# A change to a kernel

A Trainium2 kernel in raw Bass. Each change is traced through the code before it is run; then its result is given, and at the end why.

## The inputs

From the reference program:

~~~python
D_MODEL = 2048
BATCH = 1
SEQ = 256
DEPTH = 1
N_Q_HEADS = 16
N_KV_HEADS = 4
Q_GROUP = N_Q_HEADS // N_KV_HEADS
HEAD_DIM = 128
WINDOW = 128
BLOCK = 128
ATTN_WIDTH = N_Q_HEADS * HEAD_DIM
KV_WIDTH = N_KV_HEADS * HEAD_DIM
SSM_WIDTH = D_MODEL // 2
SSM_GROUP = 16
SSM_GROUPS = SSM_WIDTH // SSM_GROUP
SSM_STATE = 64
DT_MIN = 1e-3
DT_MAX = 1e-1
PEER_HEADS = 8
N_KEYS = 128
N_EXPERTS = N_KEYS * N_KEYS
PEER_QDIM = 256
PEER_HALF = PEER_QDIM // 2
PEER_TOPK = 16
PEER_TOKEN_BLOCK = 128
RMS_EPS = 1e-6
IN_WIDTH = ATTN_WIDTH + 2 * KV_WIDTH + SSM_WIDTH + 2 * D_MODEL
IN_SPLITS = (ATTN_WIDTH, ATTN_WIDTH + KV_WIDTH, ATTN_WIDTH + 2 * KV_WIDTH,
             ATTN_WIDTH + 2 * KV_WIDTH + SSM_WIDTH,
             ATTN_WIDTH + 2 * KV_WIDTH + SSM_WIDTH + D_MODEL)
DEPTH_2 = 2
GRID_W = 64
CTX_LEN = 256
Q_BLOCK = 128
ROPE_THETA = 10000.0
EPS = 1e-6
ALPHA = (2 * DEPTH_2) ** 0.25
BETA = (8 * DEPTH_2) ** -0.25
N_EVEN = (DEPTH_2 + 1) // 2
N_ODD = DEPTH_2 // 2
def setup_inputs(seed=0):
    out = dict(first_inputs(seed))
    for name, value in second_inputs(seed + 1).items():
        if name != "x":
            out[name + "_2"] = value
    return out
def setup_inputs(seed=0):
    import zlib
    import numpy as np
    out = dict(_drawn_inputs(seed))
    spreads = {}
    factors = {'mix_norm_g': 4.524,
     'q_norm_g': 8.0,
     'k_norm_g': 8.0,
     'attn_sink': 5.251,
     'ssm_a_re': 8.0,
     'ssm_b_re': 3.213,
     'ssm_b_im': 3.174,
     'ssm_c_re': 3.206,
     'ssm_c_im': 3.2,
     'ffn_norm_g': 3.051,
     'ctx_2': 8.0,
     'c_ctx_2': 4.546,
     'b_mod_2': 8.0,
     'a_q_norm_2': 8.0,
     'a_w_qb_2': 8.0,
     'a_kv_norm_2': 8.0,
     'a_w_kvb_2': 4.862,
     'c_w_in_2': 3.08,
     'c_q_norm_2': 8.0,
     'c_k_norm_2': 8.0,
     'c_w_out_2': 2.977}
    for name, (base, spread) in spreads.items():
        noise = np.random.default_rng([zlib.crc32(name.encode()), seed]).standard_normal(out[name].shape)
        drawn = base * np.exp(spread * noise) if base else spread * noise
        out[name] = __import__('jax').numpy.asarray(drawn.astype(out[name].dtype))
    for name, factor in factors.items():
        out[name] = (out[name] * factor).astype(out[name].dtype)
    return out
~~~

## The kernel

This version passes the check below. Parts that the changes do not touch are left out, as marked.

~~~python
from contextlib import ExitStack
import concourse.bass as bass
from concourse import mybir
import numpy as np
F32 = mybir.dt.float32
F32R = mybir.dt.float32r
U32 = mybir.dt.uint32
ALU = mybir.AluOpType
ACT = mybir.ActivationFunctionType
AX = mybir.AxisListType.X
P = 128
T = 256
D = 2048
# ... lines 14 to 27 left out
PHASES = [("u", 8), ("v", 4), ("mix", 136), ("gate", 12), ("glu", 16), ("attno", 16),
          ("wout", 16), ("wq", 16),
          ("down0", 64), ("up0", 64), ("down1", 64), ("up1", 64),
          ("lat", 9), ("conv", 32), ("agate", 8), ("mla0", 4), ("mla1", 3), ("aout", 16),
          ("k1", 4), ("v1", 4), ("q1", 16), ("attn1", 16), ("cout", 16)]
D_, M_ = True, False
SLOTS = [(D_, M_, M_), (M_, M_), (D_, M_), (D_, M_), (M_, M_), (D_, M_), (D_, M_), (M_, M_)]
MIXED = {"mix": [t for slot in SLOTS for t in slot]}
MIX = len(MIXED["mix"])
UNITS = 64
G0, N0, A0 = {}, {}, {}
_g = _n = _a = 0
DENSE_AT = []
for _name, _c in PHASES:
    G0[_name], N0[_name], A0[_name] = _g, _n, _a
    _pat = MIXED.get(_name, [True])
    for _t in range(_c):
# ... lines 45 to 51 stand in the diff
VEC, _v = {}, 0
for _name, _c in [("mix_g", 16), ("qg", 1), ("kg", 1), ("sink", 16), ("ffn_g", 16), ("ssm_re", 64),
                  ("ssm_im", 64), ("ssm_ls", 64), ("ssm_d", 8), ("cvec", 32), ("bmod", 96),
                  ("lng", 32), ("lnb", 32), ("convw", 24), ("aqn", 4), ("akvn", 4), ("cqn", 1),
                  ("ckn", 1), ("slope", 16), ("eps", 1), ("halfpi", 1), ("tab", 32)]:
    VEC[_name] = (_v, _c)
    _v += _c
NVEC = (_v + 7) // 8 * 8
CONST = {}
_v = 0
for _name, _c in [("ident", 128), ("ones", 128), ("iota", 128), ("nd", 512), ("rm", 1024),
                  ("rg", 512), ("perm_m", 128), ("perm_g", 128), ("pick", 8)]:
    CONST[_name] = (_v, _c)
    _v += _c
NCONST = _v
def at(c, i, s):
    return c if i is None or s == 0 else i * s + c
class Tile:
    def __init__(self, phase, j, i=None, per=0, dper=None, acc=1, skip=0):
        self.i, self.gs = i, per
        self.ns = per if dper is None else dper
# ... lines 73 to 76 left out
        self.n0 = N0[phase] + jd
        self.par = self.n0 % 2
        self.a0 = A0[phase] + (4 * jd if phase.startswith("mla") else jd)
# ... lines 80 to 83 left out
    def bank(self):
        return self.a0 % 4
    def bank_free(self):
        return at(self.a0 // 4 + 1, self.i, self.ns // 4)
    def next(self):
        t = Tile.__new__(Tile)
        t.i, t.gs, t.ns, t.n0 = self.i, self.gs, self.ns, self.n0 + 1
        t.g0 = DENSE_AT[t.n0] if t.n0 < NDENSE else None
        t.slot = t.g0 % RING if t.g0 is not None else None
        t.par = t.n0 % 2
# ... lines 94 to 106 left out
class Loop:
# ... lines 108 to 115 left out
    def __exit__(self, *a):
        if a[0] is None:
# ... lines 118 to 121 left out
def build(nc, stream, vecs, consts, x_in, ctx_in, ssm_b, ssm_c, subkeys, out):
    es = ExitStack()
    with es:
        base = (nc.sbuf_base + 31) // 32 * 32
        top = nc.sbuf_usable_end
        mem = {}
        def place(name, shape, dt, off):
            n = int(np.prod(shape[1:])) * 4
            assert base + off + n <= top, (name, off + n, top - base)
            mem[name] = nc.alloc_sbuf_tensor_at(name, shape, dt, offset=base + off)
            return mem[name]
        K = 1024
# ... lines 134 to 141 left out
        Dd = (base + o + 1792 + 768 + 191) // 256 * 256 + 64 - base
# ... lines 143 to 145 left out
        qku = place("qku", [P, 28, T], F32, Dd + 48 * K)
        v_tok = place("v_tok", [P, 2, 512], F32, Dd + 76 * K)
        gates = place("gates", [P, 32, T], F32, Dd + 80 * K)
        TA = Dd + 112 * K
        sq = place("sq", [P, 2, 4, T], F32, TA)
        rs = place("rs", [P, 2, T], F32, TA + 8 * K)
        ht = place("ht", [P, KC, T], F32, Dd + 80 * K)
        sq5 = place("sq5", [P, 5, T], F32, TA)
        rq5 = place("rq5", [P, 5, T], F32, TA + 5 * K)
        sco = place("sco", [P, 2, T], F32, TA + 11 * K)
        prt = place("prt", [P, 2, T], F32, TA + 13 * K)
        st = small[:, 16:32]
        cs = small[:, 32:64].rearrange("p (k s) -> p k s", s=2)
        s5_r, s5_fh, s5_fl, s5_kr, s5_ki = (small[:, 64 + 64 * n:128 + 64 * n] for n in range(5))
        s5w = place("s5w", [P, 14, 64], F32, TA + 10 * K)
        b_st = place("b_st", [P, 2, 2, 2, P], F32, Dd + 4 * K)
        c_out = place("c_out", [P, 2, 8, 3, 32], F32, Dd + 8 * K)
        c_st = place("c_st", [P, 2, 8, 32], F32, Dd + 14 * K)
        rot = place("rot", [P, 3, 2, 16, 16], F32, Dd + 80 * K)
        ph = place("ph", [P, 3, 8, 32], F32, Dd + 86 * K)
# ... lines 166 to 173 stand in the diff
        rt = cst[:, _nd:_nd + 512].rearrange("p (a b c) -> p a b c", a=2, b=16)
        ya_hi = place("ya_hi", [P, 8, T], F32R, Dd)
        ya_lo = place("ya_lo", [P, 8, T], F32R, Dd + 8 * K)
        m_lo = place("m_lo", [P, KC, T], F32R, Dd + 48 * K)
        m_hi = place("m_hi", [P, KC, T], F32R, Dd + 96 * K)
        sg = place("sg", [P, 2, 512], F32, Dd + 68 * K)
        HE = P // 2
        ab = place("ab", [P, HE, T], F32, Dd + 48 * K)
        sk = place("sk", [P, 16, P], F32, Dd + 48 * K)
        kt = place("kt", [P, 3, T], F32, TA)
        ix = place("ix", [P, 2, 3, P], F32, TA + 3 * K)
        sv = place("sv", [P, 2, PH, TOPK], F32, TA + 6 * K)
        qs = place("qs", [P, 4, T], F32, TA + 7 * K)
        tv = place("tv", [P, 2, 16, TOPK], F32, TA + 11 * K)
        ti = place("ti", [P, 2, 16, TOPK], F32, TA + 13 * K)
        vv = place("vv", [P, 4, 2, TOPK], F32, TA + 15 * K)
        ii = place("ii", [P, 4, 2, TOPK], U32, TA + 15 * K + 512)
        mt = place("mt", [P, P], F32, TA + 16 * K)
        cand = place("cand", [P, TOPK, TOPK], F32, TA + 7 * K)
        cand2 = place("cand2", [P, TOPK, TOPK], F32, TA + 8 * K)
        eq = place("eq", [P, 2, TOPK, TOPK], F32, TA + 9 * K)
        oh2 = place("oh2", [P, 2, 8, P], F32, TA + 3 * K)
        oh1 = place("oh1", [P, 2, 8, HE], F32, TA + 11 * K)
        wp_hi = place("wp_hi", [P, 2, T], F32R, TA + 3 * K)
        wp_lo = place("wp_lo", [P, 2, T], F32R, TA + 5 * K)
# ... lines 199 to 216 left out
        qn = place("qn", [P, 4, N2], F32, Dd + 64 * K)
        kn = place("kn", [P, 4, N2], F32, Dd + 72 * K)
        vn = place("vn", [P, 4, N2], F32, Dd + 80 * K)
        mrt = place("mrt", [P, 2, N2], F32, Dd + 88 * K)
        mst = place("mst", [P, 2, 16], F32, Dd + 92 * K)
        qr = place("qr", [P, 4, N2], F32, Dd)
        msc = place("msc", [P, 3, N2], F32, Dd + 8 * K)
        mpt = place("mpt", [P, 3, N2], F32, CT)
        lnm = place("lnm", [P, N2], F32, Dd + 112 * K)
        lnr = place("lnr", [P, 2, N2], F32, Dd + 114 * K)
        lns = place("lns", [P, 2, 4, N2], F32, Dd + 96 * K)
        k1 = place("k1", [P, KVH, N2], F32, Dd + 96 * K)
        v1 = place("v1", [P, 4, N2], F32, Dd + 104 * K)
        q1 = place("q1", [P, HEADS, T], F32, Dd + 112 * K)
        csp = place("csp", [P, KC, 32], F32, Dd)
        mtmp = place("mtmp", [P, 512], F32, Dd + 2 * K)
        modf = mods[:].rearrange("p l m s -> p (l m s)")
        x_save = nc.dram_tensor("x_save", [P, KC, T], F32).ap()
        def xt(a, n=1):
            return XX[:, a:a + n, T:N2]
        def head_slot(n, part):
            return xt(7 * (n % 2) + part)
        SQ, ROOT, REC, NRM, ROT_A, ROT_B = range(6)
        def x_tok(x, k, tt):
            return x[:, k, tt * P:(tt + 1) * P]
        def md(layer, part, k, seq):
            return mods[:, layer, 16 * part + k, seq:seq + 1]
        def mdd(layer, part, k, seq):
            return mods[:, layer, bass.ds(k + 16 * part, 1), seq]
        def V(name, c=0, n=1):
            a = VEC[name][0] + c
            return vec[:, a:a + n]
        def Vd(name, c):
            return vec[:, bass.ds(c + VEC[name][0], 1)]
        def C(name, a=0, b=None):
            s, n = CONST[name]
            return cst[:, s + a:s + (n if b is None else b)]
        banks = es.enter_context(nc.psum_tensor("banks", [P, 8, 512], F32))
        def bank(b, n=512, a=0):
            return banks[:, b, a:a + n]
        sems = {}
        def S(name):
            if name not in sems:
                sems[name] = es.enter_context(nc.semaphore(name))
            return sems[name]
# ... lines 262 to 264 left out
        acc_free = [S(f"acc_free{b}") for b in range(4)]
        HALF = BLK // 2
        def hi_split(act, t):
            if t.g0 is None:
                return
            act.wait_ge(tile_loaded[t.slot], t.loaded())
            if t.n0 >= 2:
                act.wait_ge(mm_done, at(DENSE_AT[t.n0 - 2] + 1, t.i, t.gs))
            for h in range(2):
                s = slice(h * HALF, (h + 1) * HALF)
                act.copy(w_hi[:, t.par, s], ring[:, t.slot, s]).then_inc(hi_done, 1)
        def lo_split(eng, t, h):
            if t.g0 is None:
                return
            eng.wait_ge(hi_done, at(2 * t.n0 + 2 - h, t.i, 2 * t.ns))
            s = slice((1 - h) * HALF, (2 - h) * HALF)
            eng.tensor_tensor(w_lo[:, t.par, s], ring[:, t.slot, s], w_hi[:, t.par, s].bitcast(F32),
                              ALU.subtract).then_inc(lo_done[h], 1)
        def wait_weights(pe, t):
# ... lines 284 to 291 stand in the diff
                    before[k]()
                if k == HALF:
                    pe.wait_ge(lo_done[0], at(t.n0 + 1, t.i, t.ns))
                for w, x in ((w_hi, xh), (w_lo, xh), (w_hi, xl)):
                    m = pe.matmul(bank(b, n), w[:, t.par, k], x(k), start=(k == 0 and w is w_hi and x is xh),
                                  stop=(k == BLK - 1 and x is xl))
            m.then_inc(mm_done, 1)
        def xh1(k): return h_hi[:, k]
        def xl1(k): return h_lo[:, k]
        def xm_hi(k): return m_hi[:, k]
        def xm_lo(k): return m_lo[:, k]
        def mix_at(v, n):
            return sum(len(slot) for slot in SLOTS[:v]) + n
        def dense_slot(c0, v):
            return Tile("mix", MIX * c0 + mix_at(v, 0))
        block = es.enter_context(nc.Block())
# ... lines 308 to 321 left out
        def _(act):
# ... lines 323 to 344 left out
            def split_hi(src, dst, ready, done, n=4, w=4, b0=0):
                for q in range(n):
                    if ready is not None:
                        act.wait_ge(ready, q + 1 + b0)
                    act.copy(dst[:, w * q:w * q + w], src[:, w * q:w * q + w]).then_inc(done, 1)
# ... lines 350 to 362 left out
                if j == 2:
                    act.wait_ge(S("s5_dve"), 1)
                    act.activation(s5_r, s5w[:, 1], ACT.Exp).then_inc(S("s5_act"), 1)
                    act.activation(s5w[:, 6:8], s5w[:, 4:6], ACT.Sin, scale=TURN).then_inc(S("s5_act"), 1)
                if j == 6:
                    tables(0)
            for j in range(4):
                hi_split(act, Tile("v", j).next())
            def mod_out(b):
                act.wait_ge(mm_done, Tile("mix", MIX * (b // 3) + mix_at((1, 4, 7)[b % 3], 1)).done())
                act.copy(mtmp[:], bank(7)).then_inc(S("mod_out"), 1)
            def mod_back(b):
                act.wait_ge(S("mod_turned"), b + 1)
                act.copy(modf[:, 8 * b:8 * b + 8], bank(7, 8)).then_inc(S("mod_read"), 1)
            def mix_out(c0, v):
                t = dense_slot(c0, v)
# ... lines 379 to 388 stand in the diff
            for c0 in range(8):
                if c0 < 7:
                    act.wait_ge(S("bu_done"), 8 * c0 + 1)
                    act.dma_start(b_st[:, 1 - c0 % 2], ssm_b[c0 + 1]).then_inc(S("b_loaded"), 16)
                    act.wait_ge(S("c_made"), c0 + 1)
                    act.dma_start(c_st[:], ssm_c[c0 + 1]).then_inc(S("c_loaded"), 16)
                if c0:
                    mod_back(3 * c0 - 1)
                mix_out(c0, 0)
                hi_split(act, dense_slot(c0, 0).next())
                mod_out(3 * c0)
                mod_back(3 * c0)
                hi_split(act, dense_slot(c0, 2).next())
                if c0:
                    gelu(c0 - 1)
                mix_out(c0, 2)
# ... lines 405 to 416 left out
            act.wait_ge(S("rot_ready"), 2 * UNITS)
            act.dma_start(C("nd"), consts[:, _nd:_nd + 512]).then_inc(S("nd_back"), 16)
            gelu(7)
            def squares(g):
                if g:
                    act.wait_ge(S("norm5_done"), g)
                act.activation(sq5[:, 0], qku[:, 16 + g], ACT.Square)
                act.activation(sq5[:, 1:5], qku[:, 4 * g:4 * g + 4], ACT.Square).then_inc(S("sq5_ready"), 1)
# ... lines 425 to 433 left out
            for j in range(12):
                t = Tile("gate", j)
                hi_split(act, t.next())
                if j == 0:
                    act.wait_ge(S("gelu_done"), 8)
                    for q in range(2):
                        act.copy(ya_hi[:, 4 * q:4 * q + 4], qku[:, 20 + 4 * q:24 + 4 * q])\
                            .then_inc(S("ya_hi_done"), 1)
                act.wait_ge(mm_done, t.done())
                act.activation(gates[:, j], bank(t.bank(), T), ACT.Sigmoid).then_inc(acc_free[t.bank()], 1)
# ... lines 444 to 447 left out
            def o_hi(q):
                act.wait_ge(S("o_ready"), 4 * q + 4)
                act.copy(h_hi[:, 4 * q:4 * q + 4], qku[:, 4 * q:4 * q + 4]).then_inc(S("o_hi_done"), 1)
            for h in range(HEADS):
# ... lines 452 to 459 left out
                act.copy(prt[:], bank(6)).then_inc(S("prt_ready"), 1)
                if h % 2:
# ... lines 462 to 466 left out
                    act.activation(sg[:, h // 2 % 2], bank(t.bank()), ACT.Sigmoid).then_inc(S("sg_ready"), 1)
# ... lines 468 to 472 left out
            for j in range(KC):
                hi_split(act, Tile("attno", j).next())
                act.wait_ge(S("merged_ready"), j + 1)
                act.copy(m_hi[:, j], gates[:, j]).then_inc(S("m_hi_done"), 1)
            def wout_square(j):
                t = Tile("wout", j)
                act.wait_ge(acc_free[t.bank()], t.bank_free() + 1)
# ... lines 480 to 493 left out
            for j in range(16):
# ... lines 495 to 499 left out
                act.copy(qs[:, j % 4], bank(t.bank(), T)).then_inc(acc_free[t.bank()], 1)
# ... lines 501 to 503 left out
            def up_act(half):
                with act.Fori(0, 16, 1) as i:
                    for j in range(4):
                        hi_split(act, Tile(f"up{half}", j, i, 4).next())
# ... lines 508 to 531 left out
            def mixer_in_hi(n, seqs):
                for q in range(4):
                    act.wait_ge(S("hm_ready"), q + 1 + 4 * n)
                    act.copy(h2_hi[:, 4 * q:4 * q + 4], hm[:, 4 * q:4 * q + 4]).then_inc(S("hm_hi"), 1)
# ... lines 536 to 548 left out
            with act.Fori(0, 8, 1) as i:
# ... lines 550 to 554 left out
                act.copy(cvc[:], bank(tc.bank())).then_inc(S("cvc_ready"), 1)
# ... lines 556 to 565 left out
            for q in range(4):
                act.copy(lh[:, 2 * q:2 * q + 2], lat[:, 2 * q:2 * q + 2]).then_inc(S("lh_done"), 1)
            for hh in range(2):
# ... lines 569 to 581 left out
                for j in range(4):
# ... lines 583 to 595 left out
                    for b in range(2):
                        act.copy(mpt[:, b], bank(b)).then_inc(S("mpt_act"), 1)
            def act_out(name, layer, n):
                act.wait_ge(S("mixed"), 1 + layer)
                src = mx if layer == 0 else q1
                for q in range(4):
                    act.copy(h2_hi[:, 4 * q:4 * q + 4, 0:n], src[:, 4 * q:4 * q + 4]).then_inc(S("mx_hi"), 1)
# ... lines 603 to 668 left out
            for h in range(HEADS):
# ... lines 670 to 677 left out
                act.copy(xt(4, 2), bank(6).rearrange("p (a t) -> p a t", a=2)).then_inc(S("h1pt_act"), 1)
# ... lines 679 to 683 left out
        def _(pool):
            def norm_lo(r):
                for q in range(2):
                    c = slice(4 * q, 4 * q + 4)
                    pool.wait_ge(S(f"h_hi_done{r}"), q + 1)
                    pool.tensor_tensor(h_lo[:, c], ht[:, c], h_hi[:, c].bitcast(F32), ALU.subtract)\
# ... lines 690 to 696 left out
            def rotation(u):
# ... lines 698 to 701 left out
                A_ = lambda a: a.unsqueeze(2).to_broadcast([P, 16, 16])
                B_ = lambda a: a.unsqueeze(1).to_broadcast([P, 16, 16])
                if u >= 3:
                    pool.wait_ge(S("pq_ready"), u - 2)
                for f, (p0, p1, p2, p3, op) in enumerate(((ca, cb, sa, sb_, ALU.subtract),
                                                          (sa, cb, ca, sb_, ALU.add))):
# ... lines 708 to 716 left out
            for u in range(UNITS):
# ... lines 718 to 720 left out
                if u + 3 < UNITS:
                    rotation(u + 3)
            for j in range(12):
                lo_split(pool, Tile("gate", j).next(), 0)
# ... lines 725 to 735 left out
            pool.wait_ge(lo_done[1], N0["down0"] + 1)
# ... lines 737 to 743 left out
            def gates_pool(half):
# ... lines 745 to 748 left out
                with pool.Fori(0, 16, 1) as i:
                    for j in range(2):
                        b0 = lambda n: at(2 * 16 * half + j + n, i, 2)
                        ts = bass.ds(i * 16 + 8 * j, 8)
                        gt = kt[:, 2, ts].unsqueeze(2).to_broadcast([P, 8, HE])
# ... lines 754 to 785 left out
        def _(dve):
# ... lines 787 to 796 left out
            def decay():
# ... lines 798 to 801 left out
                L(dve.tensor_scalar(W(8), W(3), MAGIC, MAGIC, ALU.add, ALU.subtract))
                L(dve.tensor_tensor(W(4), W(3), W(8), ALU.subtract))
                L(dve.tensor_scalar(W(9), W(4), 0.25, None, ALU.add))
                L(dve.tensor_scalar(W(8), W(9), MAGIC, MAGIC, ALU.add, ALU.subtract))
                L(dve.tensor_scalar(s5_fh, W(4), MAGIC / 4096, MAGIC / 4096, ALU.add, ALU.subtract))
                L(dve.tensor_tensor(s5_fl, W(4), s5_fh, ALU.subtract))
                dve.tensor_tensor(W(5), W(9), W(8), ALU.subtract).then_inc(S("s5_dve"), 1)
            def gains():
                dve.wait_ge(S("s5_act"), 3)
                L(dve.tensor_tensor(W(8), s5_r, W(7), ALU.mult))
                L(dve.tensor_scalar(W(8), W(8), 1.0, None, ALU.subtract))
# ... lines 813 to 815 left out
                L(dve.tensor_tensor(W(10), W(10), W(11), ALU.add))
# ... lines 817 to 819 left out
                L(dve.tensor_tensor(W(11), W(11), W(12), ALU.add))
# ... lines 821 to 823 left out
                L(dve.tensor_tensor(W(11), W(11), W(12), ALU.subtract))
# ... lines 825 to 832 left out
            def norm_lo(r):
                for q in range(2, 4):
                    c = slice(4 * q, 4 * q + 4)
                    dve.wait_ge(S(f"h_hi_done{r}"), q + 1)
                    dve.tensor_tensor(h_lo[:, c], ht[:, c], h_hi[:, c].bitcast(F32), ALU.subtract)\
# ... lines 838 to 843 left out
            def cols(a, c0):
                return a[:, 8 * c0:8 * c0 + 8].unsqueeze(2).to_broadcast([P, 8, 32])
            def phases_dve(c0):
                if c0:
                    dve.wait_ge(S("tab_ready"), c0)
                tb = TABV.unsqueeze(1).to_broadcast([P, 8, 32])
                fh, fl = cols(s5_fh, c0), cols(s5_fl, c0)
                L(dve.tensor_tensor(ph[:, 0], fh, tb, ALU.mult))
                L(dve.tensor_scalar(ph[:, 1], ph[:, 0], MAGIC, MAGIC, ALU.add, ALU.subtract))
                L(dve.tensor_tensor(ph[:, 0], ph[:, 0], ph[:, 1], ALU.subtract))
                L(dve.tensor_tensor(ph[:, 1], fl, tb, ALU.mult))
                L(dve.tensor_tensor(ph[:, 0], ph[:, 0], ph[:, 1], ALU.add))
                L(dve.tensor_scalar(ph[:, 1], ph[:, 0], 0.25, None, ALU.add))
                for f in range(2):
                    L(dve.tensor_scalar(ph[:, 2], ph[:, f], MAGIC, MAGIC, ALU.add, ALU.subtract))
                    m = dve.tensor_tensor(ph[:, f], ph[:, f], ph[:, 2], ALU.subtract)
# ... lines 860 to 863 left out
            def coeffs_dve(c0):
# ... lines 865 to 872 left out
                L(dve.tensor_tensor(co[:, :, 0], ph[:, 0], ph[:, 1], ALU.subtract))
                L(dve.tensor_tensor(co[:, :, 1], ph[:, 1], ph[:, 0], ALU.subtract))
                L(dve.tensor_tensor(ph[:, 0], c_st[:, 0], ki, ALU.mult))
                L(dve.tensor_tensor(ph[:, 1], c_st[:, 1], kr, ALU.mult))
                L(dve.tensor_tensor(ph[:, 0], ph[:, 0], ph[:, 1], ALU.add))
                dve.tensor_scalar(co[:, :, 2], ph[:, 0], -1.0, None, ALU.mult).then_inc(S("c_made"), 1)
            for j in range(8):
# ... lines 880 to 882 left out
                dve.tensor_scalar(qku[:, 20 + j], bank(t.bank(), T), 1.0, None, ALU.mult)\
# ... lines 884 to 889 left out
                    dve.wait_ge(S("cs_ready"), 1)
                    dve.tensor_copy(csp[:, :, 0:2], cs[:]).then_inc(S("csp_ready"), 1)
                if j == 3:
                    gains()
                if j == 4:
                    dve.wait_ge(S("h_pool"), 2)
                    phases_dve(0)
            for b in range(4):
                dve.wait_ge(acc_free[b], 2)
            dve.sem_inc(S("u_ready"), 1)
            for j in range(4):
                lo_split(dve, Tile("v", j).next(), 1)
                if j == 2:
                    coeffs_dve(0)
            dve.wait_ge(mm_done, Tile("v", 3).done())
            for tt in range(2):
# ... lines 906 to 911 stand in the diff
                r = rot[:, u % 3].rearrange("p f a b -> p f (a b)")
# ... lines 913 to 931 stand in the diff
                dve.wait_ge(S("scanned"), u + 1)
# ... lines 933 to 939 stand in the diff
                dve.wait_ge(S("out_done"), 8 * c0 + 8)
                if c0:
# ... lines 942 to 947 stand in the diff
                c0, v = u // 8, u % 8
                scan(u)
                if v == 1 and c0:
                    y_sum(c0 - 1)
                if u + 1 < UNITS:
                    demod(u + 1)
                remod(u)
                if u + 1 < UNITS:
                    mix_add(u + 1)
                if v in (1, 2, 4, 5, 7):
                    lo_split(dve, dense_slot(c0, (0, 0, 2, 3, 3, 5, 6, 6)[v]).next(), 1)
                if v == 3 and c0 < 7:
                    phases_dve(c0 + 1)
                if v == 6 and c0 < 7:
                    coeffs_dve(c0 + 1)
            y_sum(7)
            def heads_scaled(g):
                dve.wait_ge(S("root5"), g + 1)
                L(dve.reciprocal(rq5[:], rq5[:]))
                dve.scalar_tensor_tensor(qku[:, 16 + g], qku[:, 16 + g], V("kg"), rq5[:, 0], ALU.mult, ALU.mult)
                q = qku[:, 4 * g:4 * g + 4]
                dve.scalar_tensor_tensor(q, q, small[:, 0:1], rq5[:, 1:5], ALU.mult, ALU.mult)\
                    .then_inc(S("qk_ready"), 1)
            for j in range(12):
                lo_split(dve, Tile("gate", j).next(), 1)
                if j == 0:
                    for q in range(2):
                        dve.wait_ge(S("ya_hi_done"), q + 1)
                        dve.tensor_tensor(ya_lo[:, 4 * q:4 * q + 4], qku[:, 20 + 4 * q:24 + 4 * q],
                                          ya_hi[:, 4 * q:4 * q + 4].bitcast(F32), ALU.subtract)\
# ... lines 978 to 980 left out
                if j == 10:
                    dve.wait_ge(S("mod_read"), 24)
                    for layer in range(2):
                        L(dve.tensor_tensor(mods[:, layer], mods[:, layer],
                                            V("bmod", 48 * layer, 48).unsqueeze(2).to_broadcast([P, 48, 2]), ALU.add))
            dve.wait_ge(S("nd_back"), 16)
            def o_read(h):
                dve.wait_ge(S("pv_done"), h + 1)
                dve.tensor_copy(qku[:, h], bank(7, T)).then_inc(S("o_ready"), 1)
            def o_lo(q):
                dve.wait_ge(S("o_hi_done"), q + 1)
                s = slice(4 * q, 4 * q + 4)
                dve.tensor_tensor(h_lo[:, s], qku[:, s], h_hi[:, s].bitcast(F32), ALU.subtract)\
                    .then_inc(S("o_lo_done"), 1)
            for h in range(HEADS):
                t = Tile("glu", h)
                dve.wait_ge(S("scores_done"), h + 1)
                L(dve.scalar_tensor_tensor(sco[:].rearrange("p a t -> p (a t)"), C("nd"), V("slope", h),
                                           bank(4 + h % 2), ALU.mult, ALU.add))
# ... lines 1000 to 1005 left out
                L(dve.tensor_tensor(st[:, 8:10], st[:, 4:6], st[:, 6:8], ALU.add))
# ... lines 1007 to 1011 left out
                if h % 2:
# ... lines 1013 to 1018 left out
                    g = gates[:, 16 + h - 1:16 + h + 1]
# ... lines 1020 to 1026 left out
            def merged_lo(j):
                dve.wait_ge(S("m_hi_done"), j + 1)
                dve.tensor_tensor(m_lo[:, j], gates[:, j], m_hi[:, j].bitcast(F32), ALU.subtract)\
                    .then_inc(S("m_ready"), 1)
            for j in range(KC):
# ... lines 1032 to 1036 left out
                dve.tensor_tensor(gates[:, j], gates[:, j], bank(t.bank(), T), ALU.mult)\
                    .then_inc(acc_free[t.bank()], 1)
                dve.wait_ge(acc_free[t.bank()], t.bank_free() + 1)
                dve.tensor_tensor(gates[:, j], gates[:, j], gates[:, 16 + j], ALU.add).then_inc(S("merged_ready"), 1)
# ... lines 1041 to 1044 left out
            for j in range(KC):
# ... lines 1046 to 1048 left out
                dve.tensor_tensor(X[:, j], X[:, j], bank(t.bank(), T), ALU.add).then_inc(acc_free[t.bank()], 1)
            for b in range(4):
                dve.wait_ge(acc_free[b], 1 + A0["wq"] // 4)
            norm_apply(1, "ffn_g")
            norm_lo(1)
            def top16(vals, idx, src, tmp):
                L(dve.max(vals[:, 0:8], src))
                dve.max_index(idx[:, 0:8], vals[:, 0:8], src)
                L(dve.match_replace(tmp, vals[:, 0:8], src, LOWEST))
# ... lines 1058 to 1074 left out
            io16 = C("iota", 0, TOPK).unsqueeze(1).to_broadcast([P, TOPK, TOPK])
            vals, idx = vv[:, 0, 0], ii[:, 0, 0]
            for i in range(PH):
                for tt in range(2):
                    val1, val2, key1, key2 = (a[:, tt, bass.ds(i * 2 + f, 1), :].rearrange("p a k -> p (a k)")
                                      for a in (tv, ti) for f in range(2))
                    rows = lambda a: a.unsqueeze(2).to_broadcast([P, TOPK, TOPK])
                    cols = lambda a: a.unsqueeze(1).to_broadcast([P, TOPK, TOPK])
                    L(dve.tensor_tensor(cand[:], rows(val1), cols(val2), ALU.add))
# ... lines 1084 to 1087 left out
                    for f, kk in ((0, key1), (1, key2)):
                        L(dve.tensor_tensor(eq[:, f], rows(ii[:, 1 + f, 0]), io16, ALU.is_equal))
                        L(dve.tensor_tensor(eq[:, f], eq[:, f], cols(kk), ALU.mult))
                        L(dve.tensor_reduce(vv[:, 1 + f, 0], eq[:, f], AX, ALU.add))
                    L(dve.tensor_scalar(ix[:, tt, 0:2, bass.ds(i * TOPK, TOPK)], vv[:, 1:3, 0], 1.0, None, ALU.mult))
                    L(dve.tensor_scalar(sv[:, tt, i], vals, vals[:, 0:1], None, ALU.subtract))
            dve.sem_inc(S("sel_shifted"), 1)
            dve.wait_ge(S("sel_exp"), 1)
            L(dve.tensor_reduce(mt[:, 0:16], sv[:].rearrange("p a h k -> p (a h) k"), AX, ALU.add))
            L(dve.reciprocal(mt[:, 16:32], mt[:, 0:16]))
            for tt in range(2):
                L(dve.tensor_tensor(ix[:, tt, 2].rearrange("p (h k) -> p h k", k=TOPK), sv[:, tt],
                                    mt[:, 16 + 8 * tt:24 + 8 * tt].unsqueeze(2).to_broadcast([P, PH, TOPK]), ALU.mult))
            dve.sem_inc(S("ix_ready"), 1)
            dve.wait_ge(lo_done[1], N0["down0"] + 4 * SELECT + 1)
# ... lines 1103 to 1113 left out
            def gates_dve(half):
                dve.wait_ge(S("acts_done"), half + 1)
                dve.wait_ge(acc_free[(A0[f"up{half}"] - 1) % 4], (A0[f"up{half}"] - 1) // 4 + 2)
                cnt = lambda b, i, n: at(2 * 16 * half + b + n, i, 4)
                toks = lambda b, i: slice(8 * b, 8 * b + 8) if i is None else bass.ds(i * 32 + 8 * b, 8)
                def onehots(b, i):
                    dve.wait_ge(S("gate_mm"), cnt(b, i, 1))
                    key1 = kt[:, 0, toks(b, i)].unsqueeze(2).to_broadcast([P, 8, HE])
                    io = C("iota", half * HE, half * HE + HE).unsqueeze(1).to_broadcast([P, 8, HE])
                    dve.tensor_tensor(oh1[:, b % 2], key1, io, ALU.is_equal).then_inc(S("oh1_eq"), 1)
                    key2 = kt[:, 1, toks(b, i)].unsqueeze(2).to_broadcast([P, 8, P])
                    io = C("iota").unsqueeze(1).to_broadcast([P, 8, P])
# ... lines 1126 to 1142 left out
            def up_dve(half):
                with Loop(dve, 16, {}) as i:
                    for j in range(4):
                        t = Tile(f"up{half}", j, i, 4)
                        e = lambda n: at(64 * half + j + n, i, 4)
                        dve.wait_ge(mm_done, at(G0[f"up{half}"] + j - 1, i, 4))
# ... lines 1149 to 1151 left out
                        dve.tensor_tensor(wp_lo[:, j % 2], ab[:, i * 4 + j], wp_hi[:, j % 2].bitcast(F32),
                                          ALU.subtract).then_inc(S("wp_ready"), 1)
                        lo_split(dve, t.next(), 1)
                dve.wait_ge(mm_done, G0[f"up{half}"] + 64)
                for b in range(8):
                    x = X[:, 2 * b:2 * b + 2]
                    dve.tensor_tensor(x, x, bank(b).rearrange("p (a t) -> p a t", a=2), ALU.add)\
# ... lines 1159 to 1167 left out
            for layer in range(2):
                L(dve.tensor_scalar(mods[:, layer, 16:32], mods[:, layer, 16:32], 1.0, None, ALU.add))
            dve.wait_ge(S("ctx_loaded"), 16)
            def mixer_in(n, xs):
                for q in range(4):
                    for k in range(4 * q, 4 * q + 4):
                        for s_ in range(2):
                            m = dve.tensor_scalar(hm[:, k, s_ * T:(s_ + 1) * T], xs(k, s_), md(n, 1, k, s_),
                                                  md(n, 0, k, s_), ALU.mult, ALU.add)
                    m.then_inc(S("hm_ready"), 1)
                for q in range(4):
                    s_ = slice(4 * q, 4 * q + 4)
                    dve.wait_ge(S("hm_hi"), q + 1 + 4 * n)
                    dve.tensor_tensor(h2_lo[:, s_], hm[:, s_], h2_hi[:, s_].bitcast(F32), ALU.subtract)\
# ... lines 1182 to 1191 left out
            def rotate(x, swapped, tabs, a, n, scratch):
                L(dve.tensor_tensor(scratch, swapped, C(tabs, a, a + n), ALU.mult))
                L(dve.tensor_tensor(x, x, C(tabs, 0, n), ALU.mult))
                L(dve.tensor_tensor(x, x, scratch, ALU.add))
# ... lines 1196 to 1206 left out
            with Loop(dve, 8, {chain: 6}) as i:
# ... lines 1208 to 1220 left out
                L(dve.scalar_tensor_tensor(a, cvu[:, :, 4:4 + T], w(1), a, ALU.mult, ALU.add))
                L(dve.scalar_tensor_tensor(a, cvu[:, :, 5:5 + T], w(2), a, ALU.mult, ALU.add))
# ... lines 1223 to 1232 left out
            for q in range(4):
                dve.wait_ge(S("lh_done"), q + 1)
                s_ = slice(2 * q, 2 * q + 2)
                dve.tensor_tensor(ll[:, s_], lat[:, s_], lh[:, s_].bitcast(F32), ALU.subtract)\
# ... lines 1237 to 1277 left out
            def dve_out(name, layer, n):
                src = mx if layer == 0 else q1
                for q in range(4):
                    dve.wait_ge(S("mx_hi"), q + 1 + 4 * layer)
                    s_ = slice(4 * q, 4 * q + 4)
                    dve.tensor_tensor(h2_lo[:, s_, 0:n], src[:, s_], h2_hi[:, s_, 0:n].bitcast(F32), ALU.subtract)\
                        .then_inc(S("mx_ready"), 1)
                dve.wait_ge(S("xx_scaled"), 4 + 4 * layer)
                def step(j, i, k):
# ... lines 1287 to 1289 left out
                    for s_ in range(n // T):
                        x = XX[:, k, s_ * T:(s_ + 1) * T]
                        gcol = md(layer, 2, k, s_) if i is None else mdd(layer, 2, k, s_)
                        m = dve.scalar_tensor_tensor(x, bank(t.bank(), T, s_ * T), gcol, x, ALU.mult, ALU.add)
# ... lines 1294 to 1300 left out
                for b in range(4):
                    e = A0[name] + 16 - 4 + b
# ... lines 1303 to 1305 left out
                for q in range(4):
                    x = XX[:, 4 * q:4 * q + 4, 0:n]
                    dve.tensor_tensor(x, x, lnm[:, 0:n].unsqueeze(1).to_broadcast([P, 4, n]), ALU.subtract)\
# ... lines 1309 to 1311 left out
                for q in range(4):
# ... lines 1313 to 1316 left out
                    for k in range(4 * q, 4 * q + 4):
                        x = XX[:, k, 0:n]
                        m = dve.tensor_scalar(x, x, V("lnb", 16 * layer + k), None, ALU.add)
# ... lines 1320 to 1338 left out
            def rope_dve(nrm, swapped, a, b, final):
                L(dve.tensor_tensor(a, swapped, C("rg", T, 2 * T), ALU.mult))
                L(dve.tensor_tensor(b, nrm, C("rg", 0, T), ALU.mult))
                return dve.tensor_tensor(final, a, b, ALU.add)
# ... lines 1343 to 1386 left out
                for b in range(2):
                    dve.wait_ge(S("h1sc_done"), 2 * h + b + 1)
                    dve.tensor_reduce(st[:, b:b + 1], bank(4 + b), AX, ALU.max, negate=True)\
                        .then_inc(S("h1max_ready"), 1)
                if h:
                    att_out(h - 1)
                dve.wait_ge(S("h1exp_done"), 2 * h + 2)
                L(dve.reciprocal(st[:, 8:10], st[:, 4:6]))
                for b in range(2):
                    m = dve.tensor_scalar(xt(2 * b, 2), xt(2 * b, 2), st[:, 8 + b:9 + b], None, ALU.mult)
                m.then_inc(S("h1pr_ready"), 1)
                if h + 1 < HEADS:
                    lo_split(dve, Tile("attn1", h + 1).next(), 1)
                dve.wait_ge(S("h1tr_done"), h + 1)
                dve.tensor_copy(xt(6, 2), bank(7).rearrange("p (a t) -> p a t", a=2)).then_inc(S("h1pt_dve"), 1)
            att_out(HEADS - 1)
            dve.wait_ge(S("att_read"), HEADS)
            dve.sem_inc(S("mixed"), 1)
            dve_out("cout", 1, T)
        @block.tensor
        def _(pe):
            pe.wait_ge(S("in_ready"), 32)
            for q in range(4):
                pe.wait_ge(S("sq_ready0"), q + 1)
                for k in range(4):
                    m = pe.matmul(bank(6, T), C("ones"), sq[:, q % 2, k], start=(q + k == 0), stop=(q + k == 6))
                m.then_inc(S("sum_done0"), 1)
            def h_waits(r):
                return {0: lambda: pe.wait_ge(S("h_pool"), 2 * r + 1), 4: lambda: pe.wait_ge(S("h_pool"), 2 * r + 2),
                        8: lambda: pe.wait_ge(S("h_dve"), 2 * r + 1), 12: lambda: pe.wait_ge(S("h_dve"), 2 * r + 2)}
            for j in range(8):
                dense(pe, Tile("u", j), xh1, xl1, before={} if j else h_waits(0))
            def bu(u):
                c0, v = u // 8, u % 8
                if v == 0:
                    pe.wait_ge(S("b_loaded"), 16 * (c0 + 1))
                if u >= 2:
                    pe.wait_ge(S("bu_free"), u - 1)
                j, d = v // 2, v % 2
                s_ = slice(32 * j, 32 * j + 32)
                for f in range(2):
                    m = pe.matmul(bank(4 + u % 2, T, f * T), b_st[s_, c0 % 2, d, f], qku[s_, 20 + c0],
                                  start=True, stop=True)
                m.then_inc(S("bu_done"), 1)
            for j in range(4):
                t = Tile("v", j)
                wait_weights(pe, t)
                for tt in range(2):
                    o = Tile("v", tt)
                    if j == 0:
                        pe.wait_ge(acc_free[o.bank()], o.bank_free())
# ... lines 1438 to 1458 left out
            def ssm_out(u):
                c0, v = u // 8, u % 8
                j = v // 2
                pe.wait_ge(S("pq_ready"), u + 1)
                if v == 0 and c0:
                    pe.wait_ge(S("y_ready"), c0)
                for n, (sel, f, z) in enumerate(((0, 0, 0), (2, 0, 1), (2, 1, 0), (1, 1, 1))):
                    m = pe.matmul(banks[32 * j:32 * j + 32, 6, 0:T], c_out[:, c0 % 2, v, sel], pq[:, u % 2, f, z],
                                  start=(v % 2 == 0 and n == 0), stop=(v % 2 == 1 and n == 3))
                m.then_inc(S("out_done"), 1)
            pe.wait_ge(S("csp_ready"), 1)
            q = 0
            for u in range(UNITS):
                c0, v = u // 8, u % 8
                if u + 1 < UNITS:
                    bu(u + 1)
                if v in (0, 2, 5) and q:
                    mod_turn(q // 4 - 1)
# ... lines 1477 to 1493 stand in the diff
                        pe.wait_ge(S("root5"), j // 2)
                    for a in range(2):
                        pe.matmul(bank(4 + a), C("ones"), sq5[:, 1 + 2 * a:3 + 2 * a], start=True, stop=True)
                    pe.matmul(bank(6, T), C("ones"), sq5[:, 0], start=True, stop=True).then_inc(S("norm5_done"), 1)
            def scores(h):
                if h == 0:
                    pe.wait_ge(S("qk_ready"), 4)
                for b in range(2):
                    m = pe.matmul(bank(4 + h % 2, T, b * T), qku[:, h, b * P:(b + 1) * P], qku[:, 16 + h // GROUP],
                                  start=True, stop=True)
                m.then_inc(S("scores_done"), 1)
            def probs_turn(h):
                pe.wait_ge(S("prb_ready"), h + 1)
                for kc in range(2):
                    for b in range(2):
# ... lines 1509 to 1520 left out
            for h in range(HEADS):
                t = Tile("glu", h)
                wait_weights(pe, t)
                pe.wait_ge(acc_free[t.bank()], t.bank_free())
# ... lines 1525 to 1540 left out
            for j in range(KC):
                dense(pe, Tile("attno", j), xh1, xl1, before={4 * n: o_wait(n + 1) for n in range(4)} if j == 0 else {})
# ... lines 1543 to 1546 left out
            for j in range(KC):
                dense(pe, Tile("wout", j), xm_hi, xm_lo,
# ... lines 1549 to 1553 left out
            def sub_scores(j):
                t = Tile("wq", j)
                pe.wait_ge(acc_free[t.bank()], t.bank_free() + 1)
# ... lines 1557 to 1562 left out
            for j in range(16):
                dense(pe, Tile("wq", j), xh1, xl1, before={} if j else h_waits(1))
# ... lines 1565 to 1569 left out
            with pe.Fori(0, 16, 1) as i:
                for j in range(4):
                    dense(pe, Tile("down0", j, i, 4), xh1, xl1)
# ... lines 1573 to 1589 left out
            def up_pe(half):
                pe.wait_ge(S("gates_in"), 32 * (half + 1))
                for b in range(4):
                    a = A0[f"up{half}"] + b
                    pe.wait_ge(acc_free[a % 4], a // 4 + 1)
                def tile(j, i, first):
                    t = Tile(f"up{half}", j, i, 4, skip=0 if first else 4)
# ... lines 1597 to 1612 left out
            with pe.Fori(0, 16, 1) as i:
                for j in range(4):
                    dense(pe, Tile("down1", j, i, 4), xh1, xl1)
# ... lines 1616 to 1621 left out
            for j in range(9):
                dense(pe, Tile("lat", j), xh2, xl2, N2)
# ... lines 1624 to 1629 left out
            with pe.Fori(0, 8, 1) as i:
                for j in range(4):
                    dense(pe, Tile("conv", j, i, 4), xh2, xl2, N2)
            with pe.Fori(0, 2, 1) as i:
                for j in range(4):
                    dense(pe, Tile("agate", j, i, 4), xh2, xl2, N2)
# ... lines 1636 to 1700 left out
            def pe_out(name, layer, n):
                pe.wait_ge(S("mx_ready"), 4 + 4 * layer)
                xh, xl = (lambda k: h2_hi[:, k, 0:n]), (lambda k: h2_lo[:, k, 0:n])
                with pe.Fori(0, 4 if layer == 0 else 3, 1) as i:
                    for j in range(4):
                        dense(pe, Tile(name, j, i, 4), xh, xl, n)
                if layer:
                    for j in range(4):
                        dense(pe, Tile(name, 12 + j), xh, xl, n)
# ... lines 1710 to 1720 left out
            for j in range(4):
                dense(pe, Tile("k1", j), xh2, xl2, N2)
            def v1_tile(j):
                t = Tile("v1", j)
                wait_weights(pe, t)
                for tt in range(4):
                    o = Tile("v1", tt)
                    if j == 0:
                        pe.wait_ge(acc_free[o.bank()], o.bank_free())
# ... lines 1730 to 1755 left out
            for h in range(HEADS):
                dense(pe, Tile("q1", h), xh, xl)
# ... lines 1758 to 1769 left out
            dense(pe, Tile("attn1", 0), xh, xl)
# ... lines 1771 to 1773 left out
            for h in range(HEADS):
                if h + 1 < HEADS:
                    dense(pe, Tile("attn1", h + 1), xh, xl)
# ... lines 1777 to 1793 left out
def lay_out(inp):
    f = np.float32
    A = {k: np.asarray(v) for k, v in inp.items()}
# ... lines 1797 to 1811 left out
    parts += [np.stack([next(d) if p else next(q) for p in 8 * MIXED["mix"]]), w[32:44]]
# ... lines 1813 to 1816 left out
    up = A["peer_up"][0].reshape(P, P, D)
    parts += [down[0:64], up[0:64], down[64:], up[64:]]
# ... lines 1819 to 1922 left out
~~~

## The check

Each version is built for the chip and then run in the instruction-level simulator with its race detector on. The run must end, and the outputs must be finite and agree with the reference within bounds. A version can fail by a data race, a semaphore race, a deadlock, NaN or inf, wrong values, a read of memory that it has not written, or a refusal by the build. The simulator fills memory that was never written with NaN and refuses most reads of bytes that still belong to an earlier tile.

## Change 1, to the kernel above

~~~diff
--- before.py
+++ after.py
@@ -45,7 +45,7 @@
         if _pat[_t % len(_pat)]:
             DENSE_AT.append(_g)
             _n += 1
-            if not _name.startswith("up"):
+            if not _name.startswith("up") and _name != "mix":
                 _a += 4 if _name.startswith("mla") else 1
         _g += 1
 NTILES, NDENSE = _g, _n
@@ -166,8 +166,7 @@
         tab0 = place("tab0", [P, 2, 8, 32], F32, Dd + 89 * K)
         us2 = place("us2", [P, T], F32, Dd + 91 * K)
         pq = place("pq", [P, 2, 2, 2, T], F32, TA)
-        td = place("td", [P, 2, 2, T], F32, TA + 8 * K)
-        scn = place("scn", [P, 2, T], F32, TA + 12 * K)
+        td = place("td", [P, 2, T], F32, TA + 8 * K)
         tab1 = place("tab1", [P, 2, 8, 32], F32, TA + 14 * K)
         tab = [tab0, tab1]
         _nd = CONST["nd"][0]
@@ -284,8 +283,9 @@
             for h in range(2):
                 pe.wait_ge(lo_done[h], at(t.n0 + 1, t.i, t.ns))
         def dense(pe, t, xh, xl, n=T, b=None, before={}):
-            b = t.bank() if b is None else b
-            pe.wait_ge(acc_free[b], t.bank_free())
+            if b is None:
+                b = t.bank()
+                pe.wait_ge(acc_free[b], t.bank_free())
             pe.wait_ge(lo_done[1], at(t.n0 + 1, t.i, t.ns))
             for k in range(BLK):
                 if k in before:
@@ -379,10 +379,10 @@
                 d = 5 * c0 + (0, 2, 3, 5, 6).index(v)
                 act.wait_ge(mm_done, t.done())
                 if d < 20:
-                    m = act.copy(qku[:, d], bank(t.bank(), T))
+                    m = act.copy(qku[:, d], bank(d % 2, T))
                 else:
-                    m = act.activation(gates[:, d - 8], bank(t.bank(), T), ACT.Sigmoid)
-                m.then_inc(acc_free[t.bank()], 1)
+                    m = act.activation(gates[:, d - 8], bank(d % 2, T), ACT.Sigmoid)
+                m.then_inc(S("mix_read"), 1)
             def gelu(c0):
                 act.wait_ge(S("y_ready"), c0 + 1)
                 act.activation(qku[:, 20 + c0], us2[:], ACT.Gelu).then_inc(S("gelu_done"), 1)
@@ -906,6 +906,8 @@
                 t = Tile("v", tt)
                 dve.tensor_copy(v_tok[:, tt], bank(t.bank())).then_inc(acc_free[t.bank()], 1)
                 dve.sem_inc(acc_free[Tile("v", 2 + tt).bank()], 1)
+            crossed = bank(2).rearrange("p (z t) -> p z t", z=2)
+            scanned = bank(3).rearrange("p (z t) -> p z t", z=2)
             def turned(u, a):
                 return a[:, :, ::-1] if u % 2 else a
             def demod(u):
@@ -913,19 +915,19 @@
                 dve.wait_ge(S("rot_ready"), 2 * (u + 1))
                 dve.wait_ge(S("bu_done"), u + 1)
                 src = turned(u, bank(4 + u % 2).rearrange("p (f t) -> p f t", f=2))
-                dve.tensor_tensor(td[:, 1], src, r[:, 1:2].to_broadcast([P, 2, T]), ALU.mult)
+                dve.tensor_tensor(td[:], src, r[:, 0:1].to_broadcast([P, 2, T]), ALU.mult)
                 if u:
                     dve.wait_ge(S("scanned"), u)
-                dve.tensor_tensor(td[:, 0], src, r[:, 0:1].to_broadcast([P, 2, T]), ALU.mult).then_inc(S("bu_free"), 1)
+                dve.tensor_tensor(crossed, src, r[:, 1:2].to_broadcast([P, 2, T]), ALU.mult).then_inc(S("bu_free"), 1)
             def mix_add(u):
                 dve.wait_ge(S("bu_free"), u + 1)
-                dve.tensor_tensor(td[:, 0, 0], td[:, 0, 0], td[:, 1, 1], ALU.add)
-                dve.tensor_tensor(td[:, 0, 1], td[:, 0, 1], td[:, 1, 0], ALU.subtract).then_inc(S("td_ready"), 1)
+                dve.tensor_tensor(crossed[:, 1], td[:, 0], crossed[:, 1], ALU.add)
+                dve.tensor_tensor(crossed[:, 0], td[:, 1], crossed[:, 0], ALU.subtract).then_inc(S("td_ready"), 1)
             def scan(u):
                 dve.wait_ge(S("td_ready"), u + 1)
                 dec = s5_r[:, u:u + 1].to_broadcast([P, T])
                 for z in range(2):
-                    m = dve.tensor_tensor_scan(scn[:, z], dec, td[:, 0, z], 0.0, ALU.mult, ALU.add)
+                    m = dve.tensor_tensor_scan(scanned[:, z], dec, crossed[:, 1 - z], 0.0, ALU.mult, ALU.add)
                 m.then_inc(S("scanned"), 1)
             def remod(u):
                 r = rot[:, u % 3].rearrange("p f a b -> p f (a b)")
@@ -933,7 +935,7 @@
                 if u >= 2:
                     dve.wait_ge(S("out_done"), u - 1)
                 for f in range(2):
-                    m = dve.tensor_tensor(turned(u, pq[:, u % 2, f]), scn[:], r[:, f:f + 1].to_broadcast([P, 2, T]),
+                    m = dve.tensor_tensor(turned(u, pq[:, u % 2, f]), scanned, r[:, f:f + 1].to_broadcast([P, 2, T]),
                                           ALU.mult)
                 m.then_inc(S("pq_ready"), 1)
             def y_sum(c0):
@@ -942,6 +944,8 @@
                     dve.wait_ge(S("gelu_done"), c0)
                 dve.scalar_tensor_tensor(us2[:], qku[:, 20 + c0], V("ssm_d", c0), bank(6, T), ALU.mult, ALU.add)\
                     .then_inc(S("y_ready"), 1)
+            for b in (2, 3):
+                dve.wait_ge(acc_free[b], A0["gate"] // 4 + 1)
             demod(0)
             mix_add(0)
             for u in range(UNITS):
@@ -1477,17 +1481,23 @@
                 for n, is_dense in enumerate(SLOTS[v]):
                     t = Tile("mix", MIX * c0 + mix_at(v, n))
                     if is_dense:
-                        dense(pe, t, xh1, xl1)
+                        d = t.n0 - N0["mix"]
+                        if d < 2:
+                            pe.wait_ge(acc_free[d], A0["gate"] // 4 + 1)
+                        else:
+                            pe.wait_ge(S("mix_read"), d - 1)
+                        dense(pe, t, xh1, xl1, b=d % 2)
                     else:
                         mod_tile(t, q)
                         q += 1
                 if u:
                     ssm_out(u - 1)
             mod_turn(23)
+            pe.wait_ge(S("mix_read"), 40)
             for j in range(12):
+                if j == 2:
+                    ssm_out(UNITS - 1)
                 dense(pe, Tile("gate", j), xh1, xl1)
-                if j == 0:
-                    ssm_out(UNITS - 1)
                 if j % 2 == 1 and j < 8:
                     pe.wait_ge(S("sq5_ready"), j // 2 + 1)
                     if j > 1:
~~~

### Trace

1. The hunks in order.
- Phase table: "mix" tiles no longer advance `_a`, so `A0` of every later phase falls.
- Placement: `td` shrinks to [P, 2, T], and `scn` goes.
- `dense`: with an explicit `b` it no longer waits on `acc_free`.
- `mix_out` (ACT): reads `bank(d % 2, T)` and increments `mix_read`.
- DVE names: `crossed` is bank 2 and `scanned` is bank 3, each seen as [P, 2, 256].
- `demod`, `mix_add`, `scan`, `remod`: the `crossed` products and the scan results move to PSUM.
- DVE: two waits on `acc_free[2]` and `acc_free[3]` come before `demod(0)`.
- PE: mix tiles alternate banks 0 and 1 under `mix_read`; a wait for `mix_read` 40 comes before gate; `ssm_out(UNITS - 1)` moves from after gate tile 0 to before gate tile 2.

2. Bank numbering. `SLOTS` holds five dense entries per group (v = 0, 2, 3, 5, 6), so mix has 40 dense tiles. `A0["mix"]` is 8 + 4 = 12 before and after. The new `A0["gate"]` is 12 and the old one was 52. Since 40 is a multiple of 4, every later tile keeps its bank. Its count falls by 10, exactly the ten releases per bank that `mix_out` no longer gives. This closes.

3. Are the new waits for `A0["gate"] // 4 + 1` = 4 reachable? In the old version mix tiles 0..3 had a0 = 12..15, banks 0..3, and `dense` waited on `bank_free()` = 12 // 4 + 1 = 4. The same value was reached after v on all four banks. The u loop's literal wait of 2 looks one lower than this formula suggests, but the old mix waits show that 4 is reached. PE for d = 0, 1 and DVE for banks 2, 3 therefore wait on a met value. It includes the DVE reads of u tiles 6 and 7 and the `sem_inc` for v. This closes.

4. Mix tiles on two banks. For d ≥ 2 PE waits `mix_read >= d - 1`. Tile 2 needs 1 (tile 0 read), tile 20 needs 19 (tile 18 read), tile 39 needs 38 (tile 37 read). ACT is the only incrementer, and the Trainium skill gives ScalarE as strict FIFO, so the count names the tile. Could two buffers stall PE where four did not? In the printed part ACT issues `hi_split` of tile d + 1 after `mix_out` of tile d - 1: `mix_out(c0, 0)`, then `hi_split(act, dense_slot(c0, 0).next())`, then `hi_split(act, dense_slot(c0, 2).next())`, then `mix_out(c0, 2)`. A dense tile there already depended on the read two tiles back. Lines 405 to 416 with the remaining calls are left out, so the same order is not shown for v = 3, 5, 6. No stall appears in the printed lines.

5. The DVE arithmetic. `td[z]` is src_z times r0, and `crossed[z]` is src_z times r1. `crossed[:, 1]` becomes src0·r0 + src1·r1, the old z = 0. `crossed[:, 0]` becomes src1·r0 − src0·r1, the old z = 1. The scan reads `crossed[:, 1 - z]`, so z = 0 takes plane 1. The values match.

6. Operand legality. The Trainium skill's PSUM page allows a VectorE instruction at most one tensor input from PSUM. `demod` has the bu bank and `rot`. `mix_add` has `td` and `crossed`. `scan` has `s5_r` and `crossed`. `remod` has `scanned` and `rot`. Each has one PSUM input, and the outputs in PSUM are F32. This closes.

7. Reuse of the new buffers. `demod(u + 1)` overwrites `crossed` after `wait_ge(S("scanned"), u + 1)`, so the scan of u has read it. `td` is overwritten after `scan(u)` waited on `td_ready` u + 1. `scan(u + 1)` writes bank 3 after its wait for `td_ready` u + 2, which `mix_add(u + 1)` gives behind `remod(u)` on the DVE queue. During mix the printed uses are PE mix in banks 0/1, bu in 4/5, ssm in 6 and mod in 7, so banks 2/3 belong to DVE alone. This closes.

8. Entering gate. Gate tiles 0 and 1 use banks 0 and 1, and `mix_read` 40 covers every read of them. Gate tile 2 uses bank 2, whose `acc_free` has stood at 4 since v. The moved `ssm_out(63)`, which waits `pq_ready` 64, protects banks 2 and 3 from `scan(63)` and `remod(63)`. As a bank guard it holds.

9. Can PE reach that `ssm_out(63)`? Its order is now gate 0, gate 1, then at `j == 2` `ssm_out(UNITS - 1)`, then gate 2. The mix loop issues `ssm_out(u - 1)` for u = 1..63, so `out_done` stands at 63 before the moved call.

10. What does gate 1 need? `dense` waits `lo_done[1]` at n0 + 1, where n0 = N0["gate"] + 1. On DVE, u = 63 (v = 7) issues `lo_split(dve, dense_slot(7, 6).next(), 1)`, which is gate 0. The half for gate 1 is `lo_split(dve, Tile("gate", j).next(), 1)` with j = 0, in the gate loop.

11. DVE reaches that loop only after `y_sum(7)`, whose wait is `dve.wait_ge(S("out_done"), 8 * c0 + 8)` = 64. The 64th increment belongs to `ssm_out(63)`, which PE has placed after gate 1. So PE at gate 1 waits for DVE's `lo_done[1]`, and DVE waits for PE's `out_done`.

12. Could another increment break the cycle? Each tile contributes one to `lo_done[1]`, as the wait of n0 + 1 requires. The gate-1 half is explicitly assigned to DVE after `y_sum(7)`, while Pool's printed gate loop takes h = 0. ACT gives no way out: `gelu(7)` waits `y_ready` 8, which `y_sum(7)` gives, and it precedes the gate loop whose j = 0 `hi_split` supplies gate 1. ACT, and with it `hi_done` for gate 1, is also stuck. The old order had the 64th increment directly after gate 0, whose halves were ready.

13. Remaining place: the removal of `scn` leaves no printed user of it, and `td` keeps its base, so no space issue arises.

14. The bank guards and arithmetic hold as far as printed. The certain fault, on every schedule, is the cycle at gate tile 1: PE on `lo_done[1]`, DVE on `out_done` 64, ACT on `y_ready` 8. No race or wrong value was found ahead of it. The forecast is a deadlock.

Verdict before the run: it deadlocks (chance of passing: 3 in 100).

### Result

The version deadlocked.

~~~text
DeadlockException: Deadlock detected!
simulate(): machine quiescent with 55 timeline(s) still parked — deadlock:
  core 0 I-12602: parked on SemWait { wait: SyncWait { sync_type: semaphore, id: 105, ant_name: Some("lo_done_dve"), wait_mode: sem_ge_imm, wait_value: Some(54), wait_reg: None }, receive_overhead_ns: 29 }
  core 0 I-1
~~~

## Trying a fix

Step 11 found this cycle. The parked wait on `lo_done_dve` for 54 is gate tile 1: `N0["gate"]` is 8 + 4 + 40 = 52, n0 is 53, plus 1. The message is cut, so the partner waits are unseen. `ssm_out(UNITS - 1)` must precede gate 1.

~~~diff
--- before.py
+++ after.py
@@ -1496,5 +1496,5 @@
             pe.wait_ge(S("mix_read"), 40)
             for j in range(12):
-                if j == 2:
+                if j == 1:
                     ssm_out(UNITS - 1)
                 dense(pe, Tile("gate", j), xh1, xl1)
~~~

Gate 0 has both weight halves before `y_sum(7)`, so PE reaches `ssm_out(63)`, `out_done` becomes 64 and the DVE and ACT gate loops can start. The call still precedes gate 2, so its wait for `pq_ready` 64 guards banks 2 and 3 as before. No count changes. The risk is a second fault hidden behind the first, such as a fixed `acc_free` count or another use of `dense` with `b` in lines left out. Chance of passing: 88 in 100.

The patched version passed the check.

The pass confirms that the moved call closed the cycle; the patched version was not run on a chip. The patch cures the fault with no added wait. It gives up only the change's move of `ssm_out(UNITS - 1)`: PE's order is again gate 0, the call, gate 1. That both halves of gate 0 come before `y_sum(7)` is printed for DVE alone; for ACT and Pool the forecast guessed at left-out lines.

## Why change 1 failed

The rule comes from the code: each engine runs its own queue in order, so a PE call that supplies a count must not stand behind a `dense` tile whose weight halves are prepared only after that count is awaited. Before the change, `ssm_out(UNITS - 1)` followed gate 0, whose DVE half is issued at u = 63, ahead of `y_sum(7)`. A chip would hang as well, because its engines wait on the same semaphores (not run).

The trace in hindsight. Steps 9 to 12 decided it, and they hold. Step 4 rested partly on left-out ACT calls for v = 3, 5 and 6; the patched version keeps the two-bank scheme, so in the simulator that doubt closes. The bank guard, PSUM operand and arithmetic checks of steps 2 to 8 also agree with that pass.

To carry over. When a PE call that signals another engine is moved behind a further `dense` tile, find where the other engines prepare that tile's weight halves and check whether their queues first wait on the moved call's own increment.
